# A change to a kernel

A Trainium2 kernel in raw Bass. Each change is traced through the code before it is run; then its result is given, and at the end why.

## The inputs

From the reference program:

~~~python
D_MODEL = 1024
BATCH = 1
SEQ = 1024
DEPTH = 1
DSWA_PATTERNS = ((128, 1), (512, 4), (2048, 16))
DSWA_GROUPS = 3
DSWA_HEADS = 4
DSWA_HEAD_DIM = 64
DSWA_BLOCK = 128
CONV_CH = 256
CONV_WIDTH = 31
GLA_HEADS = 4
GLA_DK = 64
GLA_DV = 128
GLA_GATE_RANK = 16
GLA_TAU = 16.0
GLA_CHUNK = 64
SB_HEADS = 4
SB_HEAD_DIM = 64
SB_BLOCK = 128
N_BRANCH = 4
D_FF = 4 * D_MODEL
NORM_EPS = 1e-6
A_QK = DSWA_GROUPS * DSWA_HEADS * DSWA_HEAD_DIM
A_OUT = DSWA_HEADS * DSWA_HEAD_DIM
C_QK = GLA_HEADS * GLA_DK
C_V = GLA_HEADS * GLA_DV
D_W = SB_HEADS * SB_HEAD_DIM
IN_SPLITS = (A_QK, A_QK, A_QK, 2 * CONV_CH, C_QK, C_QK, C_V, C_V, GLA_GATE_RANK, D_W, D_W, D_W, N_BRANCH * D_MODEL)
IN_WIDTH = sum(IN_SPLITS)
kernel_name = "hybrid_gated_parallel_mixer_block"
_drawn_inputs = setup_inputs
def setup_inputs(seed: int = 0) -> dict:
    key = jax.random.key(seed)
    ks = jax.random.split(key, 26)
    L, D = DEPTH, D_MODEL
    def nrm(k, shape, scale):
        return jax.random.normal(k, shape, jnp.float32) * scale
    def gain(k, shape):
        return 1.0 + nrm(k, shape, 0.05)
    return {
        "x": nrm(ks[0], (BATCH, SEQ, D), 1.0),
        "c": nrm(ks[1], (BATCH, D), 1.0),
        "w_ada": nrm(ks[2], (L, D, 6 * D), 0.5 * D ** -0.5),
        "b_ada": nrm(ks[3], (L, 6 * D), 0.02),
        "g_mix": gain(ks[4], (L, D)),
        "w_in": nrm(ks[5], (L, D, IN_WIDTH), D ** -0.5),
        "q_gain": gain(ks[6], (L, DSWA_HEAD_DIM)),
        "k_gain": gain(ks[7], (L, DSWA_HEAD_DIM)),
        "conv_w": nrm(ks[8], (L, CONV_WIDTH, CONV_CH), CONV_WIDTH ** -0.5),
        "conv_b": nrm(ks[9], (L, CONV_CH), 0.02),
        "conv_ln_g": gain(ks[10], (L, CONV_CH)),
        "conv_ln_b": nrm(ks[11], (L, CONV_CH), 0.02),
        "gla_w_gate": nrm(ks[12], (L, GLA_GATE_RANK, C_QK), GLA_GATE_RANK ** -0.5),
        "gla_b_gate": nrm(ks[13], (L, C_QK), 0.1),
        "gla_o_gain": gain(ks[14], (L, GLA_DV)),
        "w_br_a": nrm(ks[15], (L, A_OUT, D), A_OUT ** -0.5),
        "w_br_b": nrm(ks[16], (L, CONV_CH, D), CONV_CH ** -0.5),
        "w_br_c": nrm(ks[17], (L, C_V, D), C_V ** -0.5),
        "w_br_d": nrm(ks[18], (L, D_W, D), D_W ** -0.5),
        "w_out": nrm(ks[19], (L, D, D), D ** -0.5),
        "g_mlp": gain(ks[20], (L, D)),
        "w_up": nrm(ks[21], (L, D, D_FF), D ** -0.5),
        "w_down": nrm(ks[22], (L, D_FF, D), D_FF ** -0.5),
    }
def setup_inputs(seed=0):
    import zlib
    import numpy as np
    out = dict(_drawn_inputs(seed))
    spreads = {}
    factors = {'q_gain': 8.0,
     'k_gain': 8.0,
     'conv_b': 8.0,
     'conv_ln_g': 5.552,
     'conv_ln_b': 27.231,
     'gla_b_gate': 4.487,
     'gla_o_gain': 5.514}
    for name, (base, spread) in spreads.items():
        noise = np.random.default_rng([zlib.crc32(name.encode()), seed]).standard_normal(out[name].shape)
        drawn = base * np.exp(spread * noise) if base else spread * noise
        out[name] = __import__('jax').numpy.asarray(drawn.astype(out[name].dtype))
    for name, factor in factors.items():
        out[name] = (out[name] * factor).astype(out[name].dtype)
    return out
~~~

## The kernel

This version passes the check below. Parts that the changes do not touch are left out, as marked.

~~~python
from contextlib import ExitStack
import concourse.bass as bass
from concourse import mybir
F32 = mybir.dt.float32
F32R = mybir.dt.float32r
U8 = mybir.dt.uint8
I32 = mybir.dt.int32
ACT = mybir.ActivationFunctionType
ALU = mybir.AluOpType
AX = mybir.AxisListType
P = 128
D = 1024
S = 1024
KT = D // P
HALF = 512
# ... lines 16 to 19 left out
RANK = 16
COL_LOW = 34 * P
COL_D = COL_LOW + RANK
COL_GATES = COL_D + 6 * P
R_AQ, R_AK, R_AV, R_CONV, R_CQ, R_CK, R_CV, R_CR, R_DQ, R_DK, R_DV, R_LOW = 0, 6, 12, 18, 22, 24, 26, 30, 34, 36, 38, 40
PROJ_ROWS = 40 * P + RANK
Y_A, Y_B, Y_C, Y_D = 0, 2, 4, 8
Y_TILES = 10
Y_FIRST = [Y_A, Y_B, Y_C, Y_D, Y_TILES]
V_BADA, V_GMIX, V_GMLP, V_CB, V_LNG, V_LNB, V_BG, V_OG, V_QG, V_KG, V_C = 0, 48, 56, 64, 66, 68, 70, 72, 73, 74, 75
V_ROWS = V_C + KT
N_MOD = 48
M_SH1, M_SC1, M_GT1, M_SH2, M_SC2, M_GT2 = 0, 8, 16, 24, 32, 40
class Kernel:
    in_use = []
def sems(nc, ctx, *names):
    Kernel.in_use += [nc.alloc_semaphore(n) for n in names]
    return Kernel.in_use[-len(names):]
def recycle_semaphores(nc):
    nc.clear_and_free_semaphores(Kernel.in_use)
    Kernel.in_use = []
    nc.all_engine_barrier()
def feature_tiles(ap):
    return ap.rearrange("(t p) c -> p t c", p=P)
ADA_COLS = 2
ADA_RING = 2
# ... lines 46 to 52 stand in the diff
    AHEAD = 3
    T1, T2, T4, T3 = range(4)
    def __init__(self, nc, k, dense, ctx, at):
        KB = 1024
        self.nc, self.k, self.dense = nc, k, dense
        self.t_full = [at(f"pr_t_full{i}", kb * KB, [P, 4, HALF]) for i, kb in enumerate((102, 32, 0, 16))]
        self.t_lo = [at(f"pr_t_lo{i}", kb * KB, [P, 4, HALF], F32R) for i, kb in enumerate((102, 32, 0, 16))]
# ... lines 60 to 70 stand in the diff
        self.stored = sems(nc, ctx, *(f"pr_stored{s}" for s in range(4)))
    def block(self, rows, kh, th):
        return rows[:, 4 * kh:4 * kh + 4, th * HALF:(th + 1) * HALF]
    def weight(self, p, i):
        raw = self.raw[p % 2]
        return {self.P1: raw[:, 0:4, 0:P], self.P6: self.sums[:, 1], self.P2: raw[:, 4:8, 0:P], self.P5: self.sums[:, 0],
                self.P7: self.sums[:, 2], self.P3: self.sums[:, 3], self.P4: raw[:, 4:8, P:2 * P]}[i]
    def tokens(self, i):
        h_hi, h_lo = self.k.h_hi, self.k.h_lo
        if i in (self.P1, self.P2, self.P3):
            kh, th = {self.P1: (0, 0), self.P2: (1, 0), self.P3: (1, 1)}[i]
            return self.block(h_hi, kh, th), self.block(h_lo, kh, th)
        t = {self.P6: self.T2, self.P5: self.T1, self.P7: self.T3, self.P4: self.T4}[i]
        return self.t_hi[t], self.t_lo[t]
    def load(self, sp, p):
        if p == 0:
# ... lines 87 to 93 stand in the diff
            act.wait_ge(self.raw_in[p % 2], 16 * (p // 2 + 1))
        else:
            act.wait_ge(self.sum_step, 4 * p + {self.P5: 1, self.P6: 2, self.P7: 3, self.P3: 4}[i])
        if q >= self.RING:
            act.wait_ge(self.done, q - self.RING + 1)
        self.nc.scalar.activation(self.hi[:, q % self.RING], self.weight(p, i), ACT.Copy).then_inc(self.hi_ready, 1)
    def low(self, dve, q):
        p, i = divmod(q, self.EACH)
        dve.wait_ge(self.hi_ready, q + 1)
        self.nc.vector.tensor_tensor(self.lo[:, q % self.RING], self.weight(p, i), self.hi[:, q % self.RING].bitcast(F32), ALU.subtract).then_inc(self.lo_ready, 1)
    def sum_pair(self, dve, p, part):
        raw = self.raw[p % 2]
        a11, a12, a21, a22 = raw[:, 0:4, 0:P], raw[:, 4:8, 0:P], raw[:, 0:4, P:2 * P], raw[:, 4:8, P:2 * P]
        s1, s2, s3, s4 = (self.sums[:, s] for s in range(4))
        if part == 0:
            dve.wait_ge(self.raw_in[p % 2], 16 * (p // 2 + 1))
            if p >= 1:
                dve.wait_ge(self.lo_ready, self.EACH * (p - 1) + self.P3 + 1)
            self.nc.vector.tensor_tensor(s1, a21, a22, ALU.add).then_inc(self.sum_step, 1)
            dve.wait_ge(self.sum_step, 4 * p + 1)
            self.nc.vector.tensor_tensor(s2, s1, a11, ALU.subtract).then_inc(self.sum_step, 1)
        else:
            self.nc.vector.tensor_tensor(s3, a11, a21, ALU.subtract).then_inc(self.sum_step, 1)
            dve.wait_ge(self.sum_step, 4 * p + 2)
            self.nc.vector.tensor_tensor(s4, a12, s2, ALU.subtract).then_inc(self.sum_step, 1)
    def bank(self, open_ps, i):
        return {self.P1: self.dense.ps[:, 0, :], self.P2: self.dense.ps[:, 0, :], self.P6: self.dense.ps[:, 1, :],
                self.P5: open_ps[:, 2, :], self.P3: open_ps[:, 2, :], self.P7: open_ps[:, 3, :], self.P4: open_ps[:, 3, :]}[i]
    def product(self, pe, open_ps, q):
# ... lines 123 to 141 left out
        hi, lo = self.tokens(i)
        split_product(self.nc, self.bank(open_ps, i), self.hi[:, q % self.RING], self.lo[:, q % self.RING], hi, lo,
                      first=not again, reopened=again).then_inc(self.done, 1)
    def keep(self, act, open_ps, q):
# ... lines 146 to 155 left out
        out = {self.P1: self.x1, self.P2: self.c11, self.P5: self.x5}[i]
        self.nc.scalar.activation(out[:, :], self.bank(open_ps, i), ACT.Copy).then_inc(self.copied, 1)
    def join(self, dve, open_ps, q):
# ... lines 159 to 161 left out
        dve.wait_ge(self.done, q + 1)
        bank = self.bank(open_ps, i)
        if i == self.P6:
            dve.wait_ge(self.copied, 3 * p + 1)
            if p >= 1:
                dve.wait_ge(self.joined, 5 * p)
            self.nc.vector.tensor_tensor(self.u2[:, :], bank, self.x1[:, :], ALU.add).then_inc(self.joined, 1)
        if i == self.P7:
            dve.wait_ge(self.copied, 3 * p + 3)
            if p >= 1:
                dve.wait_ge(self.stored[3], 16 * p)
            self.nc.vector.tensor_tensor(self.c22[:, :], bank, self.x5[:, :], ALU.add).then_inc(self.joined, 1)
            dve.wait_ge(self.joined, 5 * p + 2)
            self.nc.vector.tensor_tensor(self.c22[:, :], self.c22[:, :], self.u2[:, :], ALU.add).then_inc(self.joined, 1)
        if i == self.P3:
            if p >= 1:
                dve.wait_ge(self.stored[1], 16 * p)
            self.nc.vector.tensor_tensor(self.c12[:, :], bank, self.u2[:, :], ALU.add).then_inc(self.joined, 1)
        if i == self.P4:
            if p >= 1:
                dve.wait_ge(self.stored[2], 16 * p)
            self.nc.vector.tensor_tensor(self.c21[:, :], bank, self.u2[:, :], ALU.add).then_inc(self.joined, 1)
    def store(self, sp, p, part):
        tile, half, src = ((0, 0, self.c11), (0, 1, self.c12), (1, 0, self.c21), (1, 1, self.c22))[part]
        if part == 0:
# ... lines 187 to 193 stand in the diff
    def __init__(self, nc, k, ctx, w_in):
        self.nc, self.k = nc, k
        self.w_view = w_in[0].rearrange("(t p) n -> p t n", p=P)
        self.raw = ctx.enter_context(nc.sbuf_tensor("dn_raw", [P, 2, KT, P], F32))
        self.hi = ctx.enter_context(nc.sbuf_tensor("dn_hi", [P, 2, KT, P], F32R))
        self.lo = ctx.enter_context(nc.sbuf_tensor("dn_lo", [P, 2, KT, P], F32R))
        self.out = ctx.enter_context(nc.sbuf_tensor("dn_out", [P, 2, HALF], F32))
        self.ps = ctx.enter_context(nc.psum_tensor("dn_ps", [P, 2, HALF], F32))
        self.loaded = [nc.alloc_semaphore(f"dn_loaded{s}") for s in range(self.SLOTS)]
        self.stored = [nc.alloc_semaphore(f"dn_stored{h}") for h in range(NH)]
        self.hi_ready, self.lo_ready, self.done, self.copied = (
            nc.alloc_semaphore(f"dn_{s}") for s in ("hi_ready", "lo_ready", "done", "copied"))
# ... lines 206 to 217 stand in the diff
        self.raw_x, self.hi_x, self.lo_x = raw, hi, lo
    def slot(self, j):
        return j if j < self.SLOTS else j % 2
    def before(self, j):
        return j - 4 if j < 6 else j - 2
    def at(self, own, extra, j):
        s, width = self.slot(j), self.tiles[j][1]
        return own[:, s, :, 0:width] if s < 2 else extra[:, s - 2, :, 0:width]
    def raw_at(self, j):
        return self.at(self.raw, self.raw_x if j < self.SLOTS else None, j)
    def hi_at(self, j):
        return self.at(self.hi, self.hi_x if j < self.SLOTS else None, j)
    def lo_at(self, j):
        return self.at(self.lo, self.lo_x if j < self.SLOTS else None, j)
    def load(self, sp, j):
        column, width, row = self.tiles[j]
        if j >= self.SLOTS:
            sp.wait_ge(self.lo_ready, self.before(j) + 1)
        sp.dma_start(self.raw_at(j), self.w_view[:, :, column:column + width]).then_inc(self.loaded[self.slot(j)], 16)
    def split(self, act, j):
        act.wait_ge(self.loaded[self.slot(j)], 16 if j < self.SLOTS else 16 * (j // 2))
        if j >= self.SLOTS:
            act.wait_ge(self.done, NH * (self.before(j) + 1))
        self.nc.scalar.activation(self.hi_at(j), self.raw_at(j), ACT.Copy).then_inc(self.hi_ready, 1)
    def low(self, pool, j):
# ... lines 243 to 258 left out
    def store(self, sp, j, h):
        column, width, row = self.tiles[j]
        if j < self.first_gate:
            dest = self.k.proj[row * P:row * P + width, h * HALF:(h + 1) * HALF]
# ... lines 263 to 285 left out
            self.served += 1
    def lower(self, pool, halves):
        while self.lowered < halves:
            j, h = self.first_gate + self.lowered // NH, self.lowered % NH
            if h == 0 and j + 1 < len(self.tiles):
                self.low(pool, j + 1)
            self.lowered += 1
    def move(self, sp, halves):
        while self.moved < halves:
            j, h = self.first_gate + self.moved // NH, self.moved % NH
            if h == 0 and j + 2 < len(self.tiles):
                self.load(sp, j + 2)
            self.store(sp, j, h)
            self.moved += 1
    def finish(self, sp, tiles):
        for h in range(NH):
            sp.wait_ge(self.stored[h], 16 * (tiles - self.early))
CONV_CH = 256
CONV_WIDTH = 31
def stage_front(nc, k, dense, x, c, w_ada, b_ada, g_mix, g_mlp, conv_w, conv_b, ln_g, ln_b, b_gate, o_gain, q_gain, k_gain):
    PAD = CONV_WIDTH - 1
    C = CONV_CH // P
    N_TILES = dense.first_gate
    CHUNKS = [(M_SH1 + f, M_SC1 + f) for f in range(0, KT, ADA_COLS)]
    OPEN_CHUNKS = len(CHUNKS)
    CHUNKS += [(m, m + ADA_COLS) for m in range(M_GT1, N_MOD, 2 * ADA_COLS)]
# ... lines 312 to 321 stand in the diff
        vec_rows = ctx.enter_context(nc.sbuf_tensor("vec_rows", [P, P], F32))
        convw_rows = ctx.enter_context(nc.sbuf_tensor("convw_rows", [31, 2 * P], F32))
        c_rows = ctx.enter_context(nc.sbuf_tensor("c_rows", [KT, P], F32))
        ada_sum = ctx.enter_context(nc.sbuf_tensor("ada_sum", [P, 2, 2 * ADA_COLS * P], F32))
        ss = ctx.enter_context(nc.sbuf_tensor("fr_ss", [P, S // P], F32))
        rinv_x = ctx.enter_context(nc.sbuf_tensor("fr_rinv", [P, S // P], F32))
        base = -(-nc.sbuf_base // 64) * 64
        def at(name, offset, shape, dt=F32):
            return nc.alloc_sbuf_tensor_at(name, shape, dt, offset=base + offset)
        KB = 1024
        ada = at("ada", 0, [P, ADA_RING, KT, 2, ADA_COLS * P])
        raw_x = at("dn_raw_x", 32 * KB, [P, 2, KT, P])
        hi_x = at("dn_hi_x", 40 * KB, [P, 2, KT, P], F32R)
        lo_x = at("dn_lo_x", 48 * KB, [P, 2, KT, P], F32R)
        xn = at("xn", 56 * KB, [P, KT, S])
        x_own = at("x_rows", 88 * KB, [P, X_OWN, D])
        x_lent = nc.alloc_sbuf_tensor_at("x_lent", [P, S // P - X_OWN, D], F32, offset=k.h_base + 3 * KT * S * 2)
        x_square = at("x_square", 104 * KB, [P, D])
        hf = at("hf", 100 * KB, [P, 2, S])
        acc = at("cv_acc", 56 * KB, [P, C, S])
        centred = at("cv_centred", 64 * KB, [P, C, S])
        sq = at("cv_sq", 72 * KB, [P, C, S])
        sg = at("cv_gate", 80 * KB, [P, C, S])
        padded = at("cv_padded", 88 * KB, [P, C, PAD + S])
        rinv = at("cv_rinv", 98 * KB, [P, S])
        dense.use_extra(raw_x, hi_x, lo_x)
        pairs = Pairs(nc, k, dense, ctx, at)
# ... lines 349 to 361 left out
        padding, sig_ready, gated, tapped, mean_done, centred_ready, squared, var_done, logged, rooted, normed, scaled, swished, cv_out = sems(
# ... lines 363 to 366 left out
        TT = S // P
# ... lines 368 to 389 left out
        def _(sp):
# ... lines 391 to 397 left out
                    sp.dma_start(ada[:, slot, rows, i], ada_view[:, rows, m * P:(m + ADA_COLS) * P]).then_inc(ada_in[2 * slot + part], 16)
            for tt in range(5):
                load_x(tt)
            sp.wait_ge(vec_zeroed, 1)
            for row, src in vec[vec_first:]:
                sp.dma_start(vec_rows[row:row + src.shape[0], :], src).then_inc(vec_in, 16)
            for row, src in ((V_QG, q_gain), (V_KG, k_gain)):
                for h in range(2):
                    sp.dma_start(vec_rows[row:row + 1, 64 * h:64 * h + 64], src).then_inc(vec_in, 16)
            sp.dma_start(convw_rows[:, :], conv_w[0]).then_inc(vec_in, 16)
            load_chunk(0, 0)
            load_x(5)
            load_chunk(0, 1)
            load_x(6)
            load_x(7)
            dense.load(sp, 0)
            dense.load(sp, 1)
            load_chunk(1, 0)
            dense.load(sp, 2)
            load_chunk(1, 1)
            for n in range(2, OPEN_CHUNKS):
                for part in range(2):
                    load_chunk(n, part)
            dense.load(sp, 3)
            for j in range(dense.SLOTS, N_TILES + 2):
                dense.load(sp, j)
# ... lines 424 to 430 stand in the diff
                if j - 2 >= dense.early:
                    dense.store(sp, j - 2, 0)
                    if j - 2 < N_TILES - 1:
                        dense.store(sp, j - 2, 1)
                if j == FIRST_TAIL - 1:
                    sp.wait_ge(cv_out, C)
                    sp.dma_start(feature_tiles(k.mix[Y_B * P:Y_C * P, :]), acc[:, :, :]).then_inc(k.conv_stored, 16)
                if j - 2 == FIRST_TAIL - 1:
                    for p in range(Pairs.COUNT):
                        pairs.store(sp, p, 0)
                        if p + 2 < Pairs.COUNT:
                            pairs.load(sp, p + 2)
                        for part in (3, 1, 2):
                            pairs.store(sp, p, part)
            for part in range(4):
                sp.wait_ge(pairs.stored[part], 16 * Pairs.COUNT)
        @block.gpsimd
        def _(pool):
            nc.gpsimd.memset(k.ident[:, :], 0.0)
            nc.gpsimd.memset(k.ones[:, :], 1.0)
            nc.gpsimd.memset(k.eps[:, :], EPS)
            nc.gpsimd.memset(k.reach[:, :], 1.0).then_inc(const_step, 1)
            pool.wait_ge(const_step, 1)
            nc.gpsimd.affine_select(out=k.ident[:, :], in_=k.ident[:, :], compare_op=ALU.not_equal, fill=1.0,
                                    base=0, pattern=[[-1, P]], channel_multiplier=1).then_inc(const_ready, 1)
# ... lines 456 to 460 left out
        def _(act):
# ... lines 462 to 476 left out
            for row, src in vec[0:vec_first]:
                act.dma_start(vec_rows[row:row + src.shape[0], :], src).then_inc(vec_in, 16)
# ... lines 479 to 512 left out
            for j in range(C):
# ... lines 514 to 518 left out
            for j in range(C, 2 * C):
                for h in range(NH):
                    act.wait_ge(dense.done, NH * j + h + 1)
                    src = open_bank(j, h) if j < OPENING else dense.ps[:, h, :]
                    nc.scalar.activation(sg[:, j - C, h * HALF:(h + 1) * HALF], src, ACT.Sigmoid).then_inc(dense.copied, 1)
            for j in range(2 * C, N_TILES):
                dense.copy(act, j, 0)
                if j == FIRST_TAIL - 1:
                    act.wait_ge(cv_out, C)
                    for q in range(Pairs.AHEAD):
# ... lines 529 to 532 left out
                for t in HIGH_AFTER.get(j, ()):
                    act.wait_ge(pairs.t_step, {Pairs.T1: 3, Pairs.T2: 5, Pairs.T4: 7, Pairs.T3: 9}[t])
                    nc.scalar.activation(pairs.t_hi[t][:, :, :], pairs.t_full[t][:, :, :], ACT.Copy).then_inc(pairs.t_hi_ready, 1)
                if j == FIRST_TAIL - 1:
                    act.wait_ge(k.conv_stored, 16)
                    for q in range(N_PRODUCTS):
                        if q + Pairs.AHEAD < N_PRODUCTS:
                            pairs.high(act, q + Pairs.AHEAD)
                        pairs.keep(act, open_ps, q)
                if j == SQUARE_AFTER:
                    act.wait_ge(centred_ready, C)
                    nc.scalar.activation(sq[:, :, :].rearrange(flat), centred[:, :, :].rearrange(flat), ACT.Square).then_inc(squared, 1)
                if j == VAR_AFTER:
# ... lines 546 to 550 left out
                if j == SWISH_AFTER:
                    for c in range(C):
# ... lines 553 to 555 left out
        def _(pe):
# ... lines 557 to 593 left out
            def statistic(values, done):
                for c in range(C):
                    for h in range(NH):
                        last = nc.tensor.matmul(ps_stat[:, h, :], k.ones[:, :], values[:, c, h * HALF:(h + 1) * HALF], start=(c == 0), stop=(c == C - 1))
# ... lines 598 to 605 left out
            pe.wait_ge(c_taken, 1)
            turn(4)
            pe.wait_ge(vec_in, 16 * n_vec)
            nc.tensor.transpose(ps_v[:, 0:P], vec_rows[:, :], k.ident[:, :])
            for c2 in range(2):
                last = nc.tensor.transpose(ps_v[:, P + 32 * c2:P + 32 * c2 + 31], convw_rows[:, c2 * P:(c2 + 1) * P], k.ident[0:31, 0:31])
            last.then_inc(vec_turned, 1)
            turn(5)
            sum_chunk(0)
            turn(6)
            turn(7)
            for f in range(KT):
                opening(f)
                if f % 2 == 0 and f // 2 + 1 < OPEN_CHUNKS:
                    sum_chunk(f // 2 + 1)
            for j in range(OPENING, N_TILES):
                if j == FIRST_TAIL:
                    pe.wait_ge(dense.copied, NH * j)
                    for q in range(N_PRODUCTS):
                        pairs.product(pe, open_ps, q)
                    pe.wait_ge(pairs.copied, 3 * Pairs.COUNT)
                    pe.wait_ge(pairs.joined, 5 * (Pairs.COUNT - 1) + 1)
                for h in range(NH):
                    dense.half(pe, j, h)
                if j in SUM_AFTER:
                    sum_chunk(OPEN_CHUNKS + SUM_AFTER.index(j))
# ... lines 632 to 638 stand in the diff
        def _(dve):
            def scale_rows(tt):
                dve.wait_ge(x_rooted, tt + 1)
                nc.vector.tensor_scalar(x_rows(tt), x_rows(tt), rinv_x[:, tt:tt + 1], None, ALU.mult).then_inc(x_scaled, 1)
            def take(tt):
                dve.wait_ge(turned, 2 * tt + 2)
                nc.vector.tensor_copy(xn[:, 4:8, tt * P:(tt + 1) * P], turned_view(tt, 1)).then_inc(taken_dve, 1)
            def chain(n, first=0, last=KT):
                if first == 0 and n >= 2:
                    dve.wait_ge(ada_done, n - 1)
                for kt in range(first, last):
                    if kt % PART == 0:
                        dve.wait_ge(ada_in[2 * (n % ADA_RING) + kt // PART], 32 * (n // ADA_RING + 1))
                    ck = k.cols[:, V_C + kt:V_C + kt + 1]
                    total = ada_sum[:, n % 2, :]
                    part = ada[:, n % ADA_RING, kt].rearrange("p i c -> p (i c)")
                    if kt == 0:
                        ins = nc.vector.tensor_scalar(total, part, ck, None, ALU.mult)
                    else:
                        dve.wait_ge(ada_step, n * KT + kt)
                        ins = nc.vector.scalar_tensor_tensor(out=total, in0=part, scalar=ck, in1=total, op0=ALU.mult, op1=ALU.add)
                    ins.then_inc(ada_step, 1)
            def modulation(n):
                dve.wait_ge(ada_done, n + 1)
                for m in CHUNKS[n]:
                    last = nc.vector.tensor_tensor(k.mod[:, m:m + ADA_COLS], ps_m[:, m:m + ADA_COLS], k.cols[:, V_BADA + m:V_BADA + m + ADA_COLS],
# ... lines 665 to 678 left out
            def tap(j):
                for c in range(C):
# ... lines 681 to 683 left out
                    else:
                        dve.wait_ge(tapped, C * (j - 1) + c + 1)
# ... lines 686 to 688 left out
            def difference(n):
                def high(kh, th):
                    return pairs.block(k.h_hi, kh, th).bitcast(F32)
                def low(kh, th):
                    return pairs.block(k.h_lo, kh, th).bitcast(F32)
                t1, t2, t4, t3 = (t[:, :, :] for t in pairs.t_full)
                part = pairs.t_part[:, :, :]
                out, a, b, op = {
                    1: (t1, high(0, 1), high(0, 0), ALU.subtract), 2: (part, low(0, 1), low(0, 0), ALU.subtract), 3: (t1, t1, part, ALU.add),
                    4: (t2, high(1, 1), t1, ALU.subtract), 5: (t2, t2, low(1, 1), ALU.add),
                    6: (t4, high(1, 0), t2, ALU.subtract), 7: (t4, t4, low(1, 0), ALU.add),
                    8: (t3, t2, high(0, 0), ALU.subtract), 9: (t3, t3, low(0, 0), ALU.subtract)}[n]
                if n == 1:
                    dve.wait_ge(dense.done, NH * (OPENING + 1))
                if n > 2:
                    dve.wait_ge(pairs.t_step, n - 1)
                nc.vector.tensor_tensor(out, a, b, op).then_inc(pairs.t_step, 1)
            def low_difference(t):
                dve.wait_ge(pairs.t_hi_ready, t + 1)
                nc.vector.tensor_tensor(pairs.t_lo[t][:, :, :], pairs.t_full[t][:, :, :], pairs.t_hi[t][:, :, :].bitcast(F32),
                                        ALU.subtract).then_inc(pairs.t_lo_ready, 1)
# ... lines 710 to 741 left out
            take(7)
            low_weights(1)
            low_weights(2)
            for n in range(OPEN_CHUNKS):
                if n >= 1:
                    modulation(n)
                    scale_columns(n)
                    if n + 1 < OPEN_CHUNKS:
                        chain(n + 1, 0, 3)
                low(ADA_COLS * n)
                if n + 1 < OPEN_CHUNKS:
                    chain(n + 1, 0 if n == 0 else 3, 5)
                low(ADA_COLS * n + 1)
                if n + 1 < OPEN_CHUNKS:
                    chain(n + 1, 5, KT)
            dve.wait_ge(turned, 2 * TT)
            nc.vector.memset(padded[:, :, 0:PAD], 0.0).then_inc(padding, 1)
            chain(OPEN_CHUNKS)
            dve.wait_ge(dense.copied, NH * 2 * C)
            nc.vector.tensor_tensor(padded[:, :, PAD:PAD + S], padded[:, :, PAD:PAD + S], sg[:, :, :], ALU.mult).then_inc(gated, 1)
            dve.wait_ge(gated, 1)
            dve.wait_ge(padding, 1)
            for i in range(LATE):
                if i >= 1:
                    chain(OPEN_CHUNKS + i)
# ... lines 767 to 799 stand in the diff
                pairs.low(dve, q)
            dve.wait_ge(k.conv_stored, 16)
            for q in range(N_PRODUCTS):
                p, i = divmod(q, Pairs.EACH)
                if i in (3, 4) and p + 1 < Pairs.COUNT:
                    pairs.sum_pair(dve, p + 1, i - 3)
                if q + Pairs.AHEAD < N_PRODUCTS:
                    pairs.low(dve, q + Pairs.AHEAD)
                pairs.join(dve, open_ps, q)
def split_product(nc, out, w_hi, w_lo, x_hi, x_lo, first=True, last=True, reopened=False):
    tiles = w_hi.shape[1]
    for t in range(tiles):
        begin, end = first and t == 0, last and t == tiles - 1
        nc.tensor.matmul(out, w_hi[:, t, :], x_hi[:, t, :], start=begin, stop=False, skip_group_check=reopened)
        nc.tensor.matmul(out, w_hi[:, t, :], x_lo[:, t, :], start=False, stop=False, skip_group_check=reopened)
        mm = nc.tensor.matmul(out, w_lo[:, t, :], x_hi[:, t, :], start=False, stop=end, skip_group_check=reopened)
    return mm
BF = 2
NB = D_FF // (BF * P)
TT = S // P
def stage_close(nc, k, dense, w_br, x, w_out, w_up, w_down, out):
    FROM = dense.piece // 3
    HALVES = NH * (len(dense.tiles) - dense.first_gate) - FROM
    N_TILES = D // P
    M = 4 * N_TILES
    GATE_RING, LOGIT_RING = 3, 5
# ... lines 826 to 828 left out
    with ExitStack() as ctx:
        def at(name, kb, shape, dt=F32):
            return nc.alloc_sbuf_tensor_at(name, shape, dt, offset=k.h_base + kb * 1024)
# ... lines 832 to 843 left out
        raw = at("tl_raw", 64, [P, 2, KT * P])
# ... lines 845 to 848 left out
        x1 = at("tl_x1", 172, [P, TT, D])
# ... lines 850 to 854 left out
        slot_hi = [at(f"tl_slot_hi{i}", kb, [P, 4, P], F32R) for i, kb in enumerate(SLOT_KB)]
        slot_lo = [at(f"tl_slot_lo{i}", kb + 2, [P, 4, P], F32R) for i, kb in enumerate(SLOT_KB)]
        unit = [at(f"tl_unit{i}", kb, [P, 4, P]) for i, kb in enumerate((64, 66, 68, 70, 88, 90, 56, 58, 60, 62))]
        unit_sum = [at("tl_unit_sum1", 88, [P, 4, P]), at("tl_unit_sum2", 90, [P, 4, P])]
        t_hi = [at(f"tl_t_hi{i}", kb, [P, 4, HALF], F32R) for i, kb in enumerate((72, 92, 108, 140))]
        t_lo = [at(f"tl_t_lo{i}", kb, [P, 4, HALF], F32R) for i, kb in enumerate((80, 100, 132, 148))]
        t_full = [at(f"tl_t_full{i}", kb, [P, 4, HALF]) for i, kb in enumerate((80, 100, 132, 148))]
# ... lines 862 to 866 left out
        ring_hi = [at(f"tl_ring_hi{i}", kb, [P, HALF], F32R) for i, kb in enumerate(RING_KB)]
        ring_lo = [at(f"tl_ring_lo{i}", kb + 2, [P, HALF], F32R) for i, kb in enumerate(RING_KB)]
        raw_hidden = [at(f"tl_raw_hidden{i}", kb, [P, HALF]) for i, kb in enumerate((64, 66, 68))]
# ... lines 870 to 877 left out
        raw_in = sems(nc, ctx, "tl_raw_in0", "tl_raw_in1")
# ... lines 879 to 917 left out
        CELLS = [(70, "slot", (14, P4))]
        CELLS += [(kb, "up", P1) for kb in (116, 118, 120, 122, 156, 158, 160, 162)]
        CELLS += [(kb, "up", P6) for kb in (96, 98, 100, 102, 104, 106)]
        CELLS += [(kb, "up", P5) for kb in range(72, 88, 2)]
        CELLS += [(kb, "up", P7) for kb in (108, 110, 112, 114, 132, 134, 136, 138)]
        CELLS += [(kb, "slot", (15, P3)) for kb in (88, 90)]
        CELLS += [(kb, "up", P2) for kb in (124, 126, 128, 130, 164, 166, 168, 170)]
        CELLS += [(kb, "up", P3) for kb in (8, 10, 12, 14, 24, 26, 28, 30)]
        CELLS += [(kb, "up", P4) for kb in range(140, 156, 2)]
        CELLS += [(kb, "quads", 14) for kb in range(32, 40, 2)]
        CELLS += [(kb, "quads", 15) for kb in range(48, 56, 2)]
# ... lines 929 to 931 left out
        cells = [at(f"tl_cell{i}", kb, [P, HALF]) for i, (kb, kind, key) in enumerate(CELLS)]
# ... lines 933 to 944 left out
        def row(rows, t):
# ... lines 946 to 948 left out
        def raw_at(t):
            return raw_rest[t - REST][:, :] if t >= REST else raw[:, t % 2, :]
        def wait_raw(eng, t):
            if t >= REST:
                eng.wait_ge(rest_in[t - REST], 16)
            else:
                eng.wait_ge(raw_in[t % 2], 16 * (t // 2 + 1))
# ... lines 956 to 1020 left out
        def _(sp):
# ... lines 1022 to 1047 left out
            def load(t):
                if 2 <= t < REST:
                    sp.wait_ge(lo_ready, t - 1)
                sp.dma_start(raw_at(t), w_out[0, t * P:(t + 1) * P, :]).then_inc(rest_in[t - REST] if t >= REST else raw_in[t % 2], 16)
# ... lines 1052 to 1093 left out
            def wait_cell_free(i):
                kb, kind, key = CELLS[i]
# ... lines 1096 to 1102 left out
            def load_cell(i):
# ... lines 1104 to 1107 left out
                row, column = (2 * t + w // 2) * P, w % 2 * HALF
                sp.dma_start(cells[i][:, :], w_down[0, row:row + P, column:column + HALF]).then_inc(down_in[i % 8], 16)
# ... lines 1110 to 1116 left out
            def store_out(n):
                tt, c = STORED[n]
                sp.wait_ge(summed, n + 1)
                sp.dma_start(out[0, tt * P:(tt + 1) * P, c * HALF:(c + 1) * HALF], x1[:, tt, c * HALF:(c + 1) * HALF]).then_inc(out_stored, 16)
            def load_x(tt):
                sp.dma_start(x1[:, tt], x[0, tt * P:(tt + 1) * P, :]).then_inc(x_in[tt], 16)
# ... lines 1123 to 1195 left out
        def _(act):
# ... lines 1197 to 1207 left out
            def split(t):
# ... lines 1209 to 1212 left out
                nc.scalar.activation(row(row_hi, t), raw_at(t), ACT.Copy).then_inc(hi_ready, 1)
# ... lines 1214 to 1234 left out
            def norm(tt):
# ... lines 1236 to 1238 left out
                nc.scalar.activation(scaled_tokens(tt)[:, :], x1[:, tt], ACT.Square, accum_out=ss[:, tt:tt + 1]).then_inc(squared, 1)
# ... lines 1240 to 1400 left out
        def _(pe):
# ... lines 1402 to 1421 left out
            def out_tile(tt, c, t0, t1):
                slot = tt % 2
                for t in range(t0, t1):
                    cols = slice(c * HALF, (c + 1) * HALF)
                    last = split_product(nc, pair(slot)[:, c, :], mj_hi[:, slot, t:t + 1, :], mj_lo[:, slot, t:t + 1, :],
                                         row(row_hi, t)[:, cols].unsqueeze(1), row(row_lo, t)[:, cols].unsqueeze(1),
# ... lines 1428 to 1553 left out
        def _(dve):
# ... lines 1555 to 1570 left out
            def low_row(t):
                dve.wait_ge(hi_ready, t + 1)
                nc.vector.tensor_tensor(row(row_lo, t), raw_at(t), row(row_hi, t).bitcast(F32), ALU.subtract).then_inc(lo_ready, 1)
# ... lines 1574 to 1610 left out
            def evict(tt):
                dve.wait_ge(x_in[tt], 16)
                for c in range(NH):
                    cols = slice(c * HALF, (c + 1) * HALF)
                    dve.wait_ge(out_done, NH * tt + c + 1)
                    nc.vector.tensor_tensor(x1[:, tt, cols], x1[:, tt, cols], pair(tt % 2)[:, c, :], ALU.add).then_inc(evicted, 1)
            def scale_tokens(tt):
                dve.wait_ge(rooted, tt + 1)
                nc.vector.tensor_scalar(scaled_tokens(tt)[:, :], x1[:, tt], rinv[:, tt:tt + 1], None, ALU.mult).then_inc(normed, 1)
# ... lines 1620 to 1628 left out
            def difference(n):
                b_of = {11: (0, 0), 12: (1, 0), 21: (0, 1), 22: (1, 1)}
                def high(q):
                    return tokens_of(h_hi, *b_of[q]).bitcast(F32)
                def low(q):
                    return tokens_of(h_lo, *b_of[q]).bitcast(F32)
                t1, t2, t3, t4 = (t[:, :, :] for t in t_full)
                if n > 2:
                    dve.wait_ge(t_step, n - 1)
                if n == 1:
                    dve.wait_ge(h_lo_ready, TT)
                    dve.wait_ge(out_done, NH * TT)
                    nc.vector.tensor_tensor(t1, high(12), high(11), ALU.subtract).then_inc(t_step, 1)
                elif n == 2:
                    nc.vector.tensor_tensor(t2, low(12), low(11), ALU.subtract).then_inc(t_step, 1)
                elif n == 3:
                    nc.vector.tensor_tensor(t1, t1, t2, ALU.add).then_inc(t_step, 1)
                elif n == 4:
                    nc.vector.tensor_tensor(t2, high(22), t1, ALU.subtract).then_inc(t_step, 1)
                elif n == 5:
                    nc.vector.tensor_tensor(t2, t2, low(22), ALU.add).then_inc(t_step, 1)
                elif n == 6:
                    nc.vector.tensor_tensor(t3, t2, high(11), ALU.subtract).then_inc(t_step, 1)
                elif n == 7:
                    nc.vector.tensor_tensor(t3, t3, low(11), ALU.subtract).then_inc(t_step, 1)
                elif n == 8:
                    nc.vector.tensor_tensor(t4, high(21), t2, ALU.subtract).then_inc(t_step, 1)
                else:
                    nc.vector.tensor_tensor(t4, t4, low(21), ALU.add).then_inc(t_step, 1)
            def low_difference(i):
                dve.wait_ge(t_hi_ready, i + 1)
                nc.vector.tensor_tensor(t_lo[i][:, :, :], t_full[i][:, :, :], t_hi[i][:, :, :].bitcast(F32), ALU.subtract).then_inc(t_lo_ready, 1)
            def combine(b, n):
                u2 = first_product[b % 2][:, :]
                own = square[b % 2]
                if n == 1:
                    dve.wait_ge(up_done, up_count(b, P6))
                    dve.wait_ge(taken, nth(b))
                    nc.vector.tensor_tensor(u2, u2, bank_of(b, 1), ALU.add).then_inc(combined[0], 1)
                elif n == 2:
# ... lines 1669 to 1672 left out
                    nc.vector.tensor_tensor(own[:, 1, 1, :], u2, bank_of(b, 3), ALU.add).then_inc(combined[1], 1)
# ... lines 1674 to 1676 left out
                elif n == 4:
                    dve.wait_ge(up_done, up_count(b, P3))
                    nc.vector.tensor_tensor(own[:, 0, 1, :], u2, bank_of(b, 2), ALU.add).then_inc(combined[3], 1)
                else:
                    dve.wait_ge(up_done, up_count(b, P4))
                    nc.vector.tensor_tensor(own[:, 1, 0, :], u2, bank_of(b, 3), ALU.add).then_inc(combined[4], 1)
# ... lines 1683 to 1730 left out
            def evict_down(i, tt, part):
                rows = [x1[:, tt + 4 * h, c * HALF:(c + 1) * HALF] for h, c in ((0, 0), (0, 1), (1, 0), (1, 1))]
# ... lines 1733 to 1830 left out
            for n in (1, 2, 3):
                difference(n)
            for kh in range(2):
                low_slot("plain", 1, (0, kh))
            for n in (4, 5):
                difference(n)
            for kh in range(2):
                low_slot("plain", 1, (1, kh))
            low_difference(0)
            difference(6)
            difference(7)
            difference(8)
            low_difference(1)
# ... lines 1844 to 1847 left out
            low_difference(2)
            sum_units(PLAIN, 4)
            difference(9)
# ... lines 1851 to 1855 left out
            low_difference(3)
# ... lines 1857 to 1912 left out
ROW = A_HEADS * E + 2 * A_HEADS
# ... lines 1914 to 1930 left out
def stage_window(nc, k, dense):
# ... lines 1932 to 1939 left out
        return sum(1 for at in PIECE_AT if at < n)
    ROWS = 6
    TT = S // P
# ... lines 1943 to 1949 left out
    with ExitStack() as ctx:
        base = -(-nc.sbuf_base // 64) * 64
        def at(name, kb, shape, dt=F32):
            return nc.alloc_sbuf_tensor_at(name, shape, dt, offset=base + int(kb * 1024))
# ... lines 1954 to 2006 left out
        def _(sp):
            def load_v(i):
                row = (R_AV + 2 * (2 - i)) * P
                if i >= 2:
                    sp.wait_ge(turned, 4 * (i - 1))
                sp.dma_start(vT[i % 2][:, :, :], feature_tiles(k.proj[row:row + 2 * P, :])).then_inc(v_in[i], 16)
            def load_qk(m):
                g, which = PAIRS_IN[m]
                row = ((R_AK if which else R_AQ) + 2 * g) * P
                first = tile_of(g, which, 0)
                sp.dma_start(qk[:, first:first + 2, :], feature_tiles(k.proj[row:row + 2 * P, :])).then_inc(qk_in[m], 16)
            def load_part(i):
                for s in range(ROWS):
                    sp.wait_ge(stored[s], 16 * len([n for n in range(8 * (i + 1)) if n % ROWS == s]))
                sp.dma_start(part[:, i], k.window[i].rearrange("(t p) c -> p t c", p=P)).then_inc(part_in, 16)
# ... lines 2022 to 2029 left out
            for n, (g, u) in enumerate(UNITS):
# ... lines 2031 to 2035 left out
                if n < LAST:
                    sp.wait_ge(o_copied, n + 1)
                    sp.wait_ge(exped, A_HEADS * (n + 1))
                    tokens = k.window[2 - g].rearrange("(m r) c -> r m c", r=UNIT_STEP[g])
# ... lines 2040 to 2050 left out
        def _(act):
# ... lines 2052 to 2064 left out
            for t in range(len(TILES)):
                dense.serve(act, FROM + halves_by(t))
                act.wait_ge(summed, t + 1)
                sums = ps_n[t % 2][:, :, :].rearrange("p h c -> p (h c)")
                nc.scalar.activation(sums, sums, ACT.Ln, scale=1.0 / E, bias=k.eps[:, 0:1]).then_inc(logged, 1)
                act.wait_ge(logged, t + 1)
                nc.scalar.activation(sums, sums, ACT.Exp, scale=-0.5).then_inc(rooted, 1)
# ... lines 2072 to 2093 left out
        def _(pe):
            def sums(t):
# ... lines 2096 to 2160 left out
            for t in range(len(TILES)):
# ... lines 2162 to 2165 left out
                sums(t)
# ... lines 2167 to 2181 left out
        def _(dve):
# ... lines 2183 to 2230 left out
            def norm(t):
                g, which, j = TILES[t]
                dve.wait_ge(rooted, t + 1)
                row = V_KG if which else V_QG
                tile = qk[:, tile_of(g, which, j), :]
                nc.vector.scalar_tensor_tensor(out=tile, in0=tile, scalar=k.cols[:, row:row + 1], in1=ps_n[t % 2][:, :, :].rearrange("p h c -> p (h c)"),
# ... lines 2237 to 2320 left out
def stage_gla(nc, k, w_gate, dense):
# ... lines 2322 to 2326 left out
    with ExitStack() as ctx:
# ... lines 2328 to 2330 left out
        def at(name, kb, shape, dt=F32):
            return nc.alloc_sbuf_tensor_at(name, shape, dt, offset=base + kb * 1024)
# ... lines 2333 to 2385 left out
        def _(sp):
            sp.wait_ge(k.stick_stored, 16)
            dense.finish(sp, dense.first_gate - dense.tail)
# ... lines 2389 to 2391 left out
            sp.dma_start(q[:, :, :], feature_tiles(k.proj[R_CQ * P:(R_CQ + 2) * P, :])).then_inc(qk_in, 16)
# ... lines 2393 to 2400 left out
            for m, row in enumerate((R_AQ + 4, R_AK + 4, R_AQ + 2, R_AK + 2)):
                first = (8, 10, 4, 6)[m]
                sp.dma_start(k.window_qk[:, first:first + 2, :], feature_tiles(k.proj[row * P:(row + 2) * P, :])).then_inc(k.qk_in[m], 16)
# ... lines 2404 to 2438 left out
        def _(pe):
# ... lines 2440 to 2494 left out
            def sums(h):
# ... lines 2496 to 2529 left out
            for h in range(GLA_HEADS):
                dense.pieces(pe, 2)
                sums(h)
# ... lines 2533 to 2683 left out
def stage_stick(nc, k, dense):
# ... lines 2685 to 2687 left out
    with ExitStack() as ctx:
# ... lines 2689 to 2734 left out
        def _(sp):
# ... lines 2736 to 2738 left out
            sp.dma_start(qk[:, :, :], feature_tiles(k.proj[R_DQ * P:(R_DQ + 4) * P, :])).then_inc(q_loaded, 16)
# ... lines 2740 to 2744 left out
        def _(pe):
# ... lines 2746 to 2767 left out
            def sums(n):
# ... lines 2769 to 2797 left out
            for n in range(N + LAG):
# ... lines 2799 to 2804 left out
                if 2 <= n < N + 2:
                    sums(n - 2)
# ... lines 2807 to 2922 left out
def build(nc, a, out):
# ... lines 2924 to 2927 left out
    k.window = nc.dram_tensor("window", (2, S, ROW), F32, kind="Internal").ap()
# ... lines 2929 to 2931 left out
    with ExitStack() as ctx:
        def sb(name, shape, dt=F32):
            return ctx.enter_context(nc.sbuf_tensor(name, shape, dt))
# ... lines 2935 to 2979 left out
~~~

## The check

Each version is built for the chip and then run in the instruction-level simulator with its race detector on. The run must end, and the outputs must be finite and agree with the reference within bounds. A version can fail by a data race, a semaphore race, a deadlock, NaN or inf, wrong values, a read of memory that it has not written, or a refusal by the build. The simulator fills memory that was never written with NaN and refuses most reads of bytes that still belong to an earlier tile. The race detector takes semaphore waits and drains, with what follows from them, as order. Queue order serves between TensorE's matmuls and transposes, except in the row-tile case below; on another engine it does not order a compute instruction's write after an earlier compute instruction's read, whatever the distance. It also counts as data races, when nothing orders them, two engines on one PSUM bank and 32-partition quadrant, reads included; two matmuls from different row tiles of one tiling mode into one bank and quadrant; and two Pool instructions in which different Q7 cores both read or both write the same 16 partitions, the cores being counted from each operand's start partition. A wait on an engine's compute instruction covers its earlier compute instructions. Most reads of SBUF or PSUM bytes last written under another tensor's name are refused, padding included.

## Change 1, to the kernel above

~~~diff
--- before.py
+++ after.py
@@ -46,7 +46,8 @@
 X_OWN = 4
 OPENING = 3
 class Pairs:
-    COUNT = 8
+    COUNT = 10
+    FIRST = [0, 2, 4, 6, 8, 10, 12, 14, 30, 32]
     P1, P6, P2, P5, P7, P3, P4 = range(7)
     EACH = 7
     RING = 4
@@ -60,11 +61,11 @@
         self.t_hi = [at(f"pr_t_hi{i}", kb * KB, [P, 4, HALF], F32R) for i, kb in enumerate((110, 40, 8, 24))]
         self.t_part = at("pr_t_part", 48 * KB, [P, 4, HALF])
         self.raw = [at(f"pr_raw{i}", kb * KB, [P, KT, 2 * P]) for i, kb in enumerate((48, 80))]
-        self.sums = at("pr_sums", 88 * KB, [P, 4, 4, P])
-        self.hi = at("pr_hi", 64 * KB, [P, self.RING, 4, P], F32R)
+        self.sums = at("pr_sums", 64 * KB, [P, 4, 4, P])
+        self.hi = at("pr_hi", 88 * KB, [P, self.RING, 4, P], F32R)
         self.lo = at("pr_lo", 72 * KB, [P, self.RING, 4, P], F32R)
-        self.x1, self.x5, self.u2, self.c11 = (at(f"pr_{n}", kb * KB, [P, HALF]) for n, kb in zip(("x1", "x5", "u2", "c11"), (56, 58, 60, 62)))
-        self.c22, self.c12, self.c21 = (at(f"pr_{n}", kb * KB, [P, HALF]) for n, kb in zip(("c22", "c12", "c21"), (96, 98, 100)))
+        self.x1, self.x5, self.u2, self.c11 = (at(f"pr_{n}", kb * KB, [P, HALF]) for n, kb in zip(("x1", "x5", "u2", "c11"), (96, 98, 100, 56)))
+        self.c22, self.c12, self.c21 = (at(f"pr_{n}", kb * KB, [P, HALF]) for n, kb in zip(("c22", "c12", "c21"), (58, 60, 62)))
         self.raw_in = sems(nc, ctx, "pr_raw_in0", "pr_raw_in1")
         self.t_step, self.t_hi_ready, self.t_lo_ready, self.sum_step, self.hi_ready, self.lo_ready, self.done, self.copied, self.joined = sems(
             nc, ctx, *(f"pr_{s}" for s in ("t_step", "t_hi_ready", "t_lo_ready", "sum_step", "hi_ready", "lo_ready", "done", "copied", "joined")))
@@ -87,7 +88,7 @@
             sp.wait_ge(self.t_step, 3)
         elif p >= 2:
             sp.wait_ge(self.lo_ready, self.EACH * (p - 1))
-        sp.dma_start(self.raw[p % 2][:, :, :], self.dense.w_view[:, :, 2 * p * P:(2 * p + 2) * P]).then_inc(self.raw_in[p % 2], 16)
+        sp.dma_start(self.raw[p % 2][:, :, :], self.dense.w_view[:, :, self.FIRST[p] * P:(self.FIRST[p] + 2) * P]).then_inc(self.raw_in[p % 2], 16)
     def high(self, act, q):
         p, i = divmod(q, self.EACH)
         if i in (self.P1, self.P2, self.P4):
@@ -187,7 +188,7 @@
             sp.wait_ge(self.copied, 3 * p + 2)
         else:
             sp.wait_ge(self.joined, 5 * p + {3: 3, 1: 4, 2: 5}[part])
-        row = (2 * p + tile) * P
+        row = (self.FIRST[p] + tile) * P
         sp.dma_start(self.k.proj[row:row + P, half * HALF:(half + 1) * HALF], src[:, :]).then_inc(self.stored[part], 16)
 class Dense:
     SLOTS = 4
@@ -206,12 +207,12 @@
         conv = [(t * P, P, t) for t in range(R_CONV, R_CONV + 4)]
         stick = [(COL_D + t * P, P, R_DQ + t) for t in range(6)]
         low = [(COL_LOW, RANK, R_LOW)]
-        linear = [(t * P, P, t) for t in range(R_CQ, R_DQ)]
-        window = [(t * P, P, t) for t in range(2 * Pairs.COUNT, R_CONV)]
+        linear = [(t * P, P, t) for t in range(R_CQ, Pairs.FIRST[8])]
+        window = [(t * P, P, t) for t in range(Pairs.FIRST[7] + 2, R_CONV)]
         gates = [(COL_GATES + i * D + n * P, P, None) for n in range(D // P) for i in range(4)]
         self.tiles = conv + stick + low + linear + window + gates
         self.early = len(conv)
-        self.tail = len(window)
+        self.tail = 1
         self.first_gate = len(self.tiles) - len(gates)
         self.piece, self.served, self.lowered, self.moved = 0, 0, 0, 0
     def use_extra(self, raw, hi, lo):
@@ -312,10 +313,10 @@
     LATE = len(CHUNKS) - OPEN_CHUNKS
     PART = KT // 2
     TAPS_EACH = 5
-    MEAN_AFTER, SQUARE_AFTER, VAR_AFTER, SWISH_AFTER = 15, 16, 18, 19
+    MEAN_AFTER, SQUARE_AFTER, VAR_AFTER, SWISH_AFTER = 15, 15, 16, 17
     LOAD_AT = (4, 5, 7, 9, 10, 12, 14, 15)
     SUM_AFTER = (5, 6, 8, 10, 11, 13, 15, 17)
-    HIGH_AFTER = {16: (Pairs.T1,), 17: (Pairs.T2, Pairs.T4), 18: (Pairs.T3,)}
+    HIGH_AFTER = {16: (Pairs.T1, Pairs.T2), 18: (Pairs.T4, Pairs.T3)}
     FIRST_TAIL = N_TILES - dense.tail
     N_PRODUCTS = Pairs.COUNT * Pairs.EACH
     with ExitStack() as ctx:
@@ -424,7 +425,7 @@
                 if j in LOAD_AT:
                     for part in range(2):
                         load_chunk(OPEN_CHUNKS + LOAD_AT.index(j), part)
-                if j == 19:
+                if j == FIRST_TAIL - 2:
                     pairs.load(sp, 0)
                     sp.wait_ge(gated, 1)
                     pairs.load(sp, 1)
@@ -632,7 +633,7 @@
                 if j == MEAN_AFTER:
                     pe.wait_ge(tapped, C * CONV_WIDTH)
                     statistic(acc, mean_done)
-                if j == VAR_AFTER - 1:
+                if j == VAR_AFTER:
                     pe.wait_ge(squared, 1)
                     statistic(sq, var_done)
         @block.vector
@@ -767,33 +768,32 @@
                     modulation(OPEN_CHUNKS + i - 1)
                 for j in range(TAPS_EACH * i, min(TAPS_EACH * (i + 1), CONV_WIDTH)):
                     tap(j)
-            for n in range(1, 4):
-                difference(n)
             dve.wait_ge(mean_done, 1)
             for c in range(C):
                 nc.vector.scalar_tensor_tensor(out=centred[:, c, :], in0=ps_stat.rearrange("p h c -> p (h c)"), scalar=-1.0 / CONV_CH,
                                                in1=acc[:, c, :], op0=ALU.mult, op1=ALU.add).then_inc(centred_ready, 1)
-            for n in range(4, 6):
-                difference(n)
-            low_difference(Pairs.T1)
-            for n in range(6, 10):
+            for n in range(1, 6):
                 difference(n)
             modulation(OPEN_CHUNKS + LATE - 1)
+            low_difference(Pairs.T1)
             low_difference(Pairs.T2)
-            low_difference(Pairs.T4)
             dve.wait_ge(rooted, 1)
             for c in range(C):
                 dve.wait_ge(centred_ready, c + 1)
                 nc.vector.tensor_tensor(acc[:, c, :], centred[:, c, :], rinv[:, :], ALU.mult).then_inc(normed, 1)
-            low_difference(Pairs.T3)
             dve.wait_ge(squared, 1)
             for c in range(C):
                 dve.wait_ge(normed, c + 1)
                 nc.vector.tensor_scalar(centred[:, c, :], acc[:, c, :], k.cols[:, V_LNG + c:V_LNG + c + 1],
                                         k.cols[:, V_LNB + c:V_LNB + c + 1], ALU.mult, ALU.add).then_inc(scaled, 1)
+            for n in range(6, 10):
+                difference(n)
             for c in range(C):
                 dve.wait_ge(swished, c + 1)
                 nc.vector.tensor_tensor(acc[:, c, :], centred[:, c, :], sq[:, c, :], ALU.mult).then_inc(cv_out, 1)
+            low_difference(Pairs.T4)
+            low_difference(Pairs.T3)
+            dve.wait_ge(cv_out, C)
             for part in range(2):
                 pairs.sum_pair(dve, 0, part)
             for q in range(Pairs.AHEAD):
~~~

### Trace

1. The diff, in order.
 - `Pairs.COUNT` goes 8 to 10, with `FIRST` giving column tiles (30 and 32 added).
 - `sums` moves to 64 KB, `hi` to 88, `x1/x5/u2` to 96/98/100, `c11` to 56, `c22/c12/c21` to 58/60/62.
 - `load` and `store` index by `FIRST[p]`.
 - `linear`, `window` and `tail` change.
 - `SQUARE_AFTER`, `VAR_AFTER`, `SWISH_AFTER` and `HIGH_AFTER` change.
 - The first pair loads move to `FIRST_TAIL - 2`.
 - The variance statistic moves to `VAR_AFTER`.
 - The vector queue is reordered: differences 1 to 5 after the centring, low T1 and T2 before the normalisation, differences 6 to 9 after the scaling, low T4 and T3 last, plus `dve.wait_ge(cv_out, C)`.

2. Tile counts. `R_CQ` is 22, so `linear` is 22..29, 8 tiles; `window` is 16 and 17. `N_TILES` = 4+6+1+8+2 = 21 (it was 25). `FIRST_TAIL` = 20, so the pair block on ScalarE runs at j = 19. Rows 30..33 go to pairs 8 and 9: columns 30·128 to 34·128, and store rows `FIRST[p] + tile` = 30..33. Every row is covered once.

3. Does ScalarE wait on `cv_out` at j = 19 before it issues what `cv_out` needs? `SWISH_AFTER` = 17 and the last `HIGH_AFTER` is 18, both below 19. No cycle there.

4. Variance at 16. ScalarE squares at j = 15 after `centred_ready`, which needs `mean_done`, given by TensorE after tile 15. TensorE then does tile 16 and waits `squared` 1, already issued. The lines at `VAR_AFTER` on ScalarE are left out; the printed part shows no cycle.

5. Last modulation. It needs `ada_done` 12, from the sum after tile 17 (`SUM_AFTER` ends at 17). Meanwhile SP at j = 18 waits `t_step` 3, which DVE reaches after `mean_done` alone; the store of tile 16 follows. T1 and T2 high parts at j = 16 wait `t_step` 3 and 5, given before that modulation. At j = 18 ScalarE waits `t_step` 7 and 9, given by DVE before `swished`. No hang found.

6. Moved buffers.
 - `sums` covers 64-72, formerly `centred`: its last read is the `cv_out` product, and the new `dve.wait_ge(cv_out, C)` stands before `sum_pair`.
 - `hi` covers 88-96, formerly `padded`: ScalarE writes it after `act.wait_ge(cv_out, C)`, which covers the earlier taps.
 - `x1` overlaps the tail of `padded` (88 KB + 8432 bytes), ordered by the same wait; `x5` and `u2` take the place of `rinv`, whose readers are covered by the `normed` waits and by `cv_out`.
 - `c11`, `c22`, `c12`, `c21` lie on `acc`, read by the conv store; both writers wait `k.conv_stored` 16.

 These are ordered.

7. The reordered differences. The offsets of the T blocks are the same for two names:
 `self.t_full = [at(f"pr_t_full{i}", ... (102, 32, 0, 16))]` and `self.t_lo = [at(f"pr_t_lo{i}", ... (102, 32, 0, 16))]`.
 Each block is 4·512·4 = 8 KB, so `low_difference(t)` overwrites `t_full[t]` in place with the low part, under the name `pr_t_lo{t}`. The question is whether any later instruction still reads `t_full[t]`.

8. Readers of T1 (102-110): differences 3 and 4 on DVE, and the high part. Both differences come in `range(1, 6)`, before `low_difference(Pairs.T1)`; the high part is awaited by `t_hi_ready`. T1 closes.

9. Readers of T2 (`t_full[1]`, 32-40): difference 5, the high part, and two more: `6: (t4, high(1, 0), t2, ALU.subtract)` and `8: (t3, t2, high(0, 0), ALU.subtract)`. New issue order on DVE: differences 1..5, modulation, `low_difference(Pairs.T1)`, `low_difference(Pairs.T2)`, normalisation, scaling, then `for n in range(6, 10)`. When difference 6 runs, bytes 32-40 KB were last written as `pr_t_lo1`, yet it reads them as `pr_t_full1`. In the old order differences 6 to 9 stood before `low_difference(Pairs.T2)`.

10. Could the two be unordered, so that a race is met first? Difference 6 waits `t_step` 5, which does not cover the low part. Between them, however, `dve.wait_ge(normed, c + 1)` waits on a DVE compute instruction issued after `low_difference(Pairs.T2)`, and a wait on an engine's compute instruction covers its earlier compute instructions. The overwrite is therefore complete on every schedule: no race, but certainly the wrong owner. The Trainium skill's warning that the DRAIN does not make a same-engine read-after-write safe is met by that wait.

11. What the read would give otherwise: T2 minus its high part, a residue, so T4 and T3 would be far off in every pair. The check refuses the read before such values reach an output.

12. Low T4 and T3 stand after difference 9, and no difference reads `t4` or `t3` later. T4's difference 7 and T3's difference 9 run before their high parts. Only T2 is affected.

13. Remaining: `COUNT` 10 gives 70 products; `pairs.copied` 30 and `joined` 46 at the end match 3 and 5 per pair. `load` for p up to 9 waits `lo_ready` 7·(p−1). `dense.finish` with `tail` 1 waits for tiles up to 19; the store and window waits are partly left out and are not guessed at.

14. Weighing: the semaphores and moved buffers come out ordered in the printed lines. The certain fault is difference 6 reading `pr_t_full1` after `pr_t_lo1` has taken the same 8 KB. It should be met in the front stage, as a refused read of bytes holding another tensor's data; wrong values would be the consequence were the read allowed.

Verdict before the run: it reads memory that it has not written, or goes out of bounds (chance of passing: 4 in 100).

### Result

The version read memory that it had not written, or went out of bounds.

~~~text
RuntimeError: Attempt to read data for sbuf tensor pr_t_full1_65 (id: 46) accessed memory that's potentially conflicting with
  - pr_t_lo1_69 (line 331, 
~~~

## Trying a fix

Step 9 found this fault: the refused tensor `pr_t_full1_65` (id 46) is T2, read by difference 6, and the conflicting `pr_t_lo1_69` is its low part on the same bytes at 32 KB. The message is cut after line 331, which belongs to `pr_t_lo1_69`.

~~~diff
--- before.py
+++ after.py
@@ -777,5 +777,4 @@
             modulation(OPEN_CHUNKS + LATE - 1)
             low_difference(Pairs.T1)
-            low_difference(Pairs.T2)
             dve.wait_ge(rooted, 1)
             for c in range(C):
@@ -792,4 +791,5 @@
                 dve.wait_ge(swished, c + 1)
                 nc.vector.tensor_tensor(acc[:, c, :], centred[:, c, :], sq[:, c, :], ALU.mult).then_inc(cv_out, 1)
+            low_difference(Pairs.T2)
             low_difference(Pairs.T4)
             low_difference(Pairs.T3)
~~~

Differences 6 and 8 now read T2 under its own name. Difference 9 waits for `t_step` 8, so both reads are over before the low part writes; T1, T2, T4, T3 keep their order for `t_hi_ready` and `t_lo_ready`. ScalarE's steps up to `cv_out` need no low part in the printed lines. The main risk is a second fault in the ten-pair schedule or in the omitted waits, hidden until now. Chance of passing: 77 in 100.

The patched version passed the check.

The pass confirms that the low part of T2, issued before differences 6 and 8 had read T2, was the only fault the check met; by the code the move cures a chip too, where it was not run. The one-line move adds no wait and keeps the change, giving up the early issue of `low_difference(Pairs.T2)` beside the normalisation. A separate 8 KB block for `pr_t_lo1` would also do, if space allows. Neither hunk was run alone.

## Why change 1 failed

The deciding rule, that most reads of bytes last written under another tensor's name are refused, comes from the check as described. In the starting kernel the same shared offsets were harmless because differences 6 to 9 were issued before `low_difference(Pairs.T2)`. By the code a chip would be harmed (not run): T4 and T3 would be built from T2's low residue, finite but wrong.

The trace in hindsight. Steps 7 to 9 decided it: the shared offsets, then the two readers of `t2` issued after the in-place overwrite. Step 10 rightly excludes a race through the `normed` wait, and step 11 names the wrong values behind the refusal. That difference 6 was the refused read follows from the issue order; the message names the tensors, not the reading instruction.

The patched version's pass, as far as the check goes, settles the doubts on the moved buffers, the 70 products and the waits in steps 3 to 6 and 13. Steps 4 and 13 rested partly on left-out lines and said so. No second fault showed.

To carry over. When a change reorders instructions around a write to bytes that another tensor's name also covers, list every reader of that other name and check that each is ordered before the write, or after its bytes have been written again under its own name.
